# A change to a kernel

A Trainium2 kernel in Tile. Each change is traced through the code before it is run; then its result is given, and at the end why.

## The inputs

From the reference program:

~~~python
D_MODEL = 1024
BATCH = 1
SEQ = 256
DEPTH = 1
PLE_DIM = 256
SGU_CHUNK = 128
SGU_GROUPS = 8
SGU_WIDTH = D_MODEL
SGU_GROUP_DIM = SGU_WIDTH // SGU_GROUPS
ATT_HEADS = 16
HEAD_DIM = 64
ATT_WIDTH = ATT_HEADS * HEAD_DIM
MOBA_BLOCK = 256
MOBA_TOPK = 3
Q_CHUNK = 64
REL_BUCKETS = 32
REL_MAX_DIST = 1024
D_FF = 4 * D_MODEL
EPS = 1e-6
SPLITS = (SGU_WIDTH, SGU_WIDTH, ATT_WIDTH, ATT_WIDTH, ATT_WIDTH, D_MODEL, D_MODEL)
IN_COLS = sum(SPLITS)
_gather_blocks = jax.vmap(jax.vmap(lambda blocks, idx: blocks[idx]))
SSD_HEAD_DIM = 64
D_SSD = D_MODEL
SSD_HEADS = D_SSD // SSD_HEAD_DIM
SSD_GROUPS = 2
SSD_STATE = 128
CONV_K = 4
SSD_CHUNK = 128
CONV_CH = D_SSD + 2 * SSD_GROUPS * SSD_STATE
ATTN_HEAD_DIM = 64
D_ATTN = D_MODEL
ATTN_Q_HEADS = D_ATTN // ATTN_HEAD_DIM
ATTN_KV_HEADS = 2
Q_PER_KV = ATTN_Q_HEADS // ATTN_KV_HEADS
D_KV = ATTN_KV_HEADS * ATTN_HEAD_DIM
WINDOW = 128
ATTN_SCALE = ATTN_HEAD_DIM ** -0.5
D_MIX = D_SSD + D_ATTN
MOE_GROUPS = 8
TOP_K = 2
def setup_inputs(seed=0):
    out = dict(first_inputs(seed))
    for name, value in second_inputs(seed + 1).items():
        if name != "x":
            out[name + "_2"] = value
    return out
def setup_inputs(seed=0):
    import zlib
    import numpy as np
    out = dict(_drawn_inputs(seed))
    spreads = {}
    factors = {'ln_v_g': 3.988,
     'ln_v_b': 6.666,
     'norm_ple_g': 5.083,
     'conv_b_2': 2.727,
     'd_skip_2': 6.491,
     'ssd_norm_2': 3.778,
     'attn_sinks_2': 5.111,
     'attn_norm_2': 2.793,
     'norm_ffn_2': 4.178,
     'norm_final_2': 2.818}
    for name, (base, spread) in spreads.items():
        noise = np.random.default_rng([zlib.crc32(name.encode()), seed]).standard_normal(out[name].shape)
        drawn = base * np.exp(spread * noise) if base else spread * noise
        out[name] = __import__('jax').numpy.asarray(drawn.astype(out[name].dtype))
    for name, factor in factors.items():
        out[name] = (out[name] * factor).astype(out[name].dtype)
    return out
~~~

## The kernel

This version passes the check below. Parts that the changes do not touch are left out, as marked.

~~~python
from contextlib import ExitStack
from itertools import islice
import concourse.bass as bass
import concourse.tile as tile
from concourse import mybir
from concourse._compat import with_exitstack
from concourse.masks import make_identity
F32 = mybir.dt.float32
F32R = mybir.dt.float32r
I32 = mybir.dt.int32
AF = mybir.ActivationFunctionType
OP = mybir.AluOpType
AX = mybir.AxisListType
PSUM = bass.MemoryType.PSUM
DRAM = bass.MemoryType.DRAM
P = 128
S = 256
NT = 2
D = 1024
KD = D // P
EPS = 1e-6
NEG = -1e30
H = 16
HD = 64
BUCKETS = 32
BIASW = 384
@with_exitstack
def mega(ctx, tc, a, out, dbg=None):
    nc = tc.nc
    a = {n: (v[0] if v.shape[0] == 1 and len(v.shape) > 1 else v) for n, v in a.items()}
    dbg = dbg or {}
    def dump(name, t):
        if name in dbg:
            nc.gpsimd.dma_start(dbg[name], t)
    def pool(stack, name, bufs=1, **kw):
        return stack.enter_context(tc.tile_pool(name=name, bufs=bufs, **kw))
    cst = pool(ctx, "cst")
    rawp = pool(ctx, "rawp", bufs=4)
    wp = pool(ctx, "wp", bufs=6)
    act = pool(ctx, "act")
    gp = pool(ctx, "gp", bufs=2)
    tt = pool(ctx, "tt")
    sm = pool(ctx, "sm", bufs=4)
    drp = pool(ctx, "drp", space=DRAM)
    acc = pool(ctx, "acc", bufs=5, space=PSUM)
    mm = pool(ctx, "mm", bufs=3, space=PSUM)
    def fence(ins, on):
        if on is not None:
            tc.add_manual_dep(ins.ins, on.ins.name, mybir.DependencyInfo(
                mybir.DependencyClass.NoSync, mybir.DependencyReason.DATA), reason="the other one goes first")
    last_pow, last_copy, sqs = [None], [None, None], {}
    def row(ap, n, name, p=gp, tag="g", eng=None):
        t = p.tile([P, n], F32, tag=tag, name=name)
        x = (eng or nc.gpsimd).dma_start(t, bass.AP(tensor=ap.tensor, offset=ap.offset, ap=[[0, P], [1, n]]))
        if p is cst or name in ("g_ln", "b_ln"):
            fence(x, last_pow[0])
        return t
    xres = act.tile([P, NT, D], F32, name="xres")
# ... lines 59 to 61 left out
    ident = cst.tile([P, P], F32, name="ident")
    make_identity(nc, ident)
    negh = cst.tile([P, 1], F32, name="negh")
    nc.gpsimd.memset(negh, -0.5)
    ones = cst.tile([P, P], F32, name="ones")
    nc.gpsimd.memset(ones, 1.0)
    tri = cst.tile([P, P], F32, name="tri")
    nc.gpsimd.affine_select(tri, ones, [[1, P]], OP.is_ge, 0.0, base=0, channel_multiplier=-1)
    gtm = cst.tile([P, P], F32, name="gtm")
    nc.gpsimd.affine_select(gtm, ones, [[-1, P]], OP.is_gt, 0.0, base=0, channel_multiplier=1)
    ltm = cst.tile([P, P], F32, name="ltm")
    nc.gpsimd.affine_select(ltm, ones, [[1, P]], OP.is_gt, 0.0, base=0, channel_multiplier=-1)
    ring, after, between, begun = [], [], [], []
    last_load = [None]
    def load(ap, shape, **kw):
        if ring:
            ring.append(ring.pop(0))
            raw = ring[-1][:, :shape[0] * shape[1]].rearrange("p (a b) -> p a b", a=shape[0])
        else:
            raw = rawp.tile([P] + shape, F32, tag="raw", name="raw")
        last_load[0] = nc.sync.dma_start(raw, ap, **kw)
        for _ in range(2 if begun and between else 0):
            nc.sync.dma_start(*between.pop(0))
        return raw
    def split(raw, shape, buf=None):
        hi, lo = buf or [wp.tile([P] + shape, F32R, tag="w" + x, name="w" + x) for x in ("hi", "lo")]
        both = [nc.scalar.copy(hi, raw), nc.vector.tensor_tensor(lo, raw, hi.bitcast(F32), op=OP.subtract)]
        on = after.pop() if after else None
        for x in both:
            fence(x, on)
        return hi, lo
    def mm3(ps, l, r, lsel, rsel, first, last):
        nc.tensor.matmul(ps, l[0][lsel], r[0][rsel], start=first, stop=False)
        nc.tensor.matmul(ps, l[0][lsel], r[1][rsel], start=False, stop=False)
        nc.tensor.matmul(ps, l[1][lsel], r[0][rsel], start=False, stop=last)
    def rms(src, dst, gain, n=D, inplace=False):
        ss = sm.tile([P, 1], F32, tag="ss", name="ss")
        sq = gp.tile([P, D], F32, tag="xn", name="sq") if inplace else dst
        nc.scalar.activation(sq, src, AF.Square, accum_out=ss)
        nc.vector.tensor_scalar(ss, ss, 1.0 / n, EPS, op0=OP.mult, op1=OP.add)
        rs = sm.tile([P, 1], F32, tag="rs", name="rs")
        last_pow[0] = nc.gpsimd.tensor_tensor(rs, ss, negh, op=OP.pow)
        nc.vector.scalar_tensor_tensor(dst, src, rs, gain, op0=OP.mult, op1=OP.mult)
    def split_ps(hi, lo, ps, scale=None):
        if scale is None:
            last_copy[0] = nc.scalar.copy(hi, ps)
            last_copy[1] = nc.vector.tensor_tensor(lo, ps, hi.bitcast(F32), op=OP.subtract)
            return last_copy[1]
        else:
            nc.scalar.mul(hi, ps, scale)
            nc.vector.scalar_tensor_tensor(lo, ps, scale, hi.bitcast(F32), op0=OP.mult, op1=OP.subtract)
    def to_t(src, hl, t, k0=0, n=KD, pp=(mm, "mm"), scale=None):
        for q in range(0, n, 4):
            w = min(4, n - q)
            ps = pp[0].tile([P, 4, P], F32, tag=pp[1], name="tps")
            for i in range(w):
                nc.tensor.transpose(ps[:, i, :], src[:, (q + i) * P:(q + i + 1) * P], ident)
            sl = (slice(None), slice(k0 + q, k0 + q + w), slice(t * P, (t + 1) * P))
            split_ps(hl[0][sl], hl[1][sl], ps[:, :w, :], scale)
    def hl_tile(p, shape, name):
        return (p.tile(shape, F32R, name=name + "hi", tag=name + "hi"),
                p.tile(shape, F32R, name=name + "lo", tag=name + "lo"))
    ts = lambda t: slice(t * P, (t + 1) * P)
    al = slice(None)
    def block_a(*args, **kw):
        for _ in steps_a(*args, **kw):
            pass
    def block_b(*args):
        for _ in steps_b(*args):
            pass
    def steps_a(hT, w, n0s, evac, spare=()):
# ... lines 133 to 140 left out
        for t in range(NT):
            for n, n0 in enumerate(n0s):
                ps = mm.tile([P, 512], F32, tag="mm", name="pa")
# ... lines 144 to 150 left out
    def steps_b(hT, ap, evac):
        raw = load(ap, [KD, 2 * P])
        ps = mm.tile([P, 2, S], F32, tag="mm", name="pb")
        for j in range(2):
            wt = split(raw[:, :, j * P:(j + 1) * P], [KD, P])
            for k in range(KD):
                mm3(ps[:, j, :], wt, hT, (al, k, al), (al, k, al), k == 0, k == KD - 1)
                if j == 1 and k == KD - 1:
                    evac(ps)
                yield 0.33
    def weave(crit, fill):
        with tc.manual_schedule(engines={mybir.EngineType.PE}):
            clock, wait = 0.0, [0.0] * len(crit)
            crit = list(crit)
            fine = lambda x: x() if callable(x) else x <= clock
            while fill or any(crit):
                for i, g in enumerate(crit):
                    if g and fine(wait[i]):
                        with soon():
                            r = next(g, None)
# ... lines 171 to 176 left out
                else:
# ... lines 178 to 182 left out
                    else:
                        clock = min([x for g, x in zip(crit, wait) if g and not callable(x)] or [clock])
    def rows_of(w, order=None):
        v = w.rearrange("(k p) n -> p k n", p=P)
        raw = None
        for kk in order or range(w.shape[0] // P):
            if kk % 2 == 0:
                raw = load(v[:, kk:kk + 2, :], [2, D])
            yield split(raw[:, kk % 2, :], [D])
    def accs(p=None, tag="acc"):
        p = p or acc
        return [[p.tile([P, 512], F32, tag=tag, name="po") for _ in range(2)] for _ in range(NT)]
    def row_mm(ps, l, wt, k, t, first, last, ns=range(2)):
        for n in ns:
            mm3(ps[t][n], l, wt, (al, k, ts(t)), (al, slice(n * 512, n * 512 + 512)), first, last)
# ... lines 198 to 200 left out
        held = []
# ... lines 202 to 215 left out
    def wide(name):
        return tuple(tt.tile([P, KD, S], F32R, tag=name + x, name=name + x) for x in ("hi", "lo"))
    hT = wide("hT")
    def normed(t, gain):
        xn = gp.tile([P, D], F32, tag="xn", name="xn")
        rms(xres[:, t, :], xn, gain)
        return xn
    cols = lambda n: slice(n * 512, (n + 1) * 512)
    def mean_sq(ss, n=D, eps=EPS):
        ms = sm.tile([P, 1], F32, tag="ss", name="ms")
        nc.vector.tensor_scalar(ms, ss[:, 0:1], 1.0 / n, eps, op0=OP.mult, op1=OP.add)
        nc.vector.scalar_tensor_tensor(ms, ss[:, 1:2], 1.0 / n, ms, op0=OP.mult, op1=OP.add)
        return ms
    def inv_root(ms):
        rs = sm.tile([P, 1], F32, tag="rs", name="rs")
        last_pow[0] = nc.gpsimd.tensor_tensor(rs, ms, negh, op=OP.pow)
        return rs
    def scaled(dst, src, rs, gain):
        for n in range(2):
            nc.vector.scalar_tensor_tensor(dst[:, cols(n)], src[:, cols(n)], rs, gain[:, cols(n)], op0=OP.mult, op1=OP.mult)
    def soon_t(xn, t):
        with soon():
            to_t(xn, hT, t, pp=(acc, "acc"))
    def add_res(t, n, ps):
        nc.vector.tensor_tensor(xres[:, t, cols(n)], xres[:, t, cols(n)], ps, op=OP.add)
    ps = acc.tile([P, 4, P], F32, tag="acc", name="warm")
# ... lines 242 to 251 left out
    def now():
        for f in later:
            f()
        later.clear()
# ... lines 256 to 258 left out
    qT = bp.tile([P, H // 2, S], F32, name="qT")
    kT = bp.tile([P, H // 2, S], F32, name="kT")
    vat = tt.tile([P, NT, D], F32, tag="atTlo", name="vat")
    w_in = a["w_in"]
    w_in_v = w_in.rearrange("(k p) n -> p k n", p=P)
    vs = bp.tile([P, NT, D], F32, name="vs")
    us = bp.tile([P, NT, D], F32, name="us")
    def bias():
        rbt = bp.tile([64, H], F32, name="rbt")
        nc.vector.memset(rbt[32:64, :], NEG)
        fence(nc.gpsimd.dma_start(rbt[0:BUCKETS, :], a["rel_bias"]), last_pow[0])
        hot = tp.tile([BUCKETS + 1, BIASW], F32, tag="s", name="hot")
        fence(nc.gpsimd.dma_start(hot, a["hot"]), last_pow[0])
        pbias = acc.tile([P, 512], F32, tag="acc", name="pbias")
        nc.tensor.matmul(pbias[:H, :BIASW], rbt[:BUCKETS + 1, :], hot, start=True, stop=True)
        brow = tp.tile([H, BIASW], F32, tag="pT", name="brow")
        nc.vector.tensor_copy(brow, pbias[:H, :BIASW])
        L, R = BIASW - 1, 16
        bdr = drp.tile([H, R, L], F32, name="bdr")
# ... lines 278 to 281 left out
    def spatial():
        wsg = gp.tile([P, 8, P], F32, tag="xn", name="wsg")
        nc.scalar.dma_start(wsg, a["w_sgu_spatial"].rearrange("g t s -> t g s"))
        for q in range(2):
            ps = acc.tile([P, 4, P], F32, tag="acc", name="wps")
            for i in range(4):
                nc.tensor.transpose(ps[:, i, :], wsg[:, 4 * q + i, :], ident)
            nc.vector.tensor_tensor(wsT[:, 4 * q:4 * q + 4, :], ps, tri[:, None, :].to_broadcast([P, 4, P]), op=OP.mult)
    W = bp.tile([P, H, S], F32, name="W")
    wsT = bp.tile([P, 8, P], F32, name="wsT")
# ... lines 292 to 298 left out
    bsr = tp.tile([8, P], F32, tag="sg", name="bsr")
    fence(nc.gpsimd.dma_start(bsr, a["b_sgu_spatial"]), last_pow[0])
    ps = acc.tile([P, 512], F32, tag="acc", name="bps")
    nc.tensor.transpose(ps[:, :8], bsr, ident[:8, :8])
    bsg = bp.tile([P, 8], F32, name="bsg")
# ... lines 304 to 306 left out
    for t in range(NT):
        st = sm.tile([P, 2, 6], F32, tag="st", name="st")
        for i in range(2):
            nc.vector.bn_stats(st[:, i, :], vs[:, t, i * 512:(i + 1) * 512])
        mv = sm.tile([P, 2], F32, tag="mv", name="mv")
        nc.vector.bn_aggr(mv, st)
        ve = sm.tile([P, 1], F32, tag="ss", name="ve")
        nc.vector.tensor_scalar(ve, mv[:, 1:2], EPS, None, op0=OP.add)
        rs = sm.tile([P, 1], F32, tag="rs", name="rs")
# ... lines 316 to 319 left out
        for q in range(2):
            ps = acc.tile([P, 4, P], F32, tag="acc", name="sps")
# ... lines 322 to 333 left out
    def ahead(gen):
        with soon():
            return next(gen, 0)
    def qk(i):
        for dst, n0 in ((qT, 2048), (kT, 3072)):
            yield from steps_b(hT, w_in_v[:, :, n0 + i * 256:n0 + (i + 1) * 256],
                               lambda ps: nc.vector.tensor_copy(dst[:, 2 * i:2 * i + 2, :], ps))
# ... lines 341 to 343 left out
    yb = tt.tile([P, NT, D], F32, tag="atThi", name="yb")
    lsum = bp.tile([P, NT, H], F32, name="lsum")
# ... lines 346 to 348 left out
    def attention():
        def scores(t, j0):
            kn = P * (t + 1)
            psc = [acc.tile([P, 2, S], F32, tag="acc", name="psc") for _ in range(2)]
# ... lines 353 to 357 left out
            for i in range(2):
                h0 = 2 * j0 + i
                s = tp.tile([P, 2, S], F32, name="s")
# ... lines 361 to 363 left out
                nm = sm.tile([P, 2], F32, tag="nm", name="nm")
# ... lines 365 to 371 left out
        def turn(t, s):
            pt = acc.tile([P, 4, P], F32, tag="acc", name="pt")
            for jj in range(2):
                for kt in range(t + 1):
                    nc.tensor.transpose(pt[:, jj * (t + 1) + kt, :], s[:, jj, ts(kt)], ident)
            pT = tp.tile([P, 4, P], F32, name="pT")
            nc.scalar.copy(pT[:, :2 * (t + 1), :], pt[:, :2 * (t + 1), :])
            return pT
        todo = [(t, half, jq) for half in range(2) for t in range(NT) for jq in range(2)]
        ss = scores(0, 0)
        yield 0.9, 3.5
        for u, (t, half, jq) in enumerate(todo):
            if jq == 0:
                pav = acc.tile([P, 8, HD], F32, tag="acc", name="pav")
# ... lines 386 to 401 left out
            if jq == 1:
                hs = slice(half * 8, half * 8 + 8)
                ri = sm.tile([P, 8], F32, tag="ri", name="ri")
# ... lines 405 to 410 left out
    sgb = bp.tile([P, NT, D], F32, tag="vs", name="sgb")
    def join(t, n):
        sl = cols(n)
        if ("y", t, n) in done and ("b", t, n) in done and ("m", t, n) not in done:
            done.add(("m", t, n))
            nc.vector.scalar_tensor_tensor(yb[:, t, sl], sgb[:, t, sl], 1.0, yb[:, t, sl], op0=OP.add, op1=OP.mult)
        if ("m", t, n) in done and ("a", t, n) in done:
            nc.vector.tensor_tensor(us[:, t, sl], us[:, t, sl], yb[:, t, sl], op=OP.add)
            done.add(("s", t, n))
    def gates():
# ... lines 421 to 424 left out
            def gate_b(n, t, ps):
                nc.scalar.activation(sgb[:, t, cols(i)], ps, AF.Tanh, scale=0.5)
                done.add(("b", t, i))
                with soon():
                    join(t, i)
            yield from steps_a(hT, w_in, [6144 + i * 512], gate_b)
        for i in range(2):
            def gate_a(n, t, ps):
                sg = tp.tile([P, 512], F32, name="sg")
                with soon():
                    nc.scalar.activation(sg, ps, AF.Tanh, scale=0.5)
                    nc.vector.scalar_tensor_tensor(us[:, t, cols(i)], sg, 1.0, us[:, t, cols(i)], op0=OP.add, op1=OP.mult)
                    done.add(("a", t, i))
                    join(t, i)
# ... lines 439 to 443 left out
    def merged():
        for n in range(2):
            for t in range(NT):
                yield 0.0, lambda: ("s", t, n) in done and ("a", t, 1) in done
                yield 0.0, 2.5
                to_t(us[:, t, cols(n)], hT, t, 4 * n, 4, pp=((mm, "mm"), (acc, "acc"))[t], scale=0.5)
                done.add(("t", t, n))
                yield 0.45, 0.5
# ... lines 452 to 458 left out
    prj = fp.tile([P, NT, D], F32, name="prj", bufs=1)
    g_ffn = row(a["norm_ffn_g"], D, "g_ffn")
    def add_norm(gain, first=None):
        cur = {}
        def done(t, n, ps):
            add_res(t, n, ps)
            if n == 0:
                cur[t] = gp.tile([P, D], F32, tag="xn", name="xn"), sm.tile([P, 2], F32, tag="sh", name="sh")
# ... lines 467 to 478 left out
    pin = fp.tile([P, NT, 256], F32, name="pin", bufs=1)
    nc.scalar.dma_start(pin, a["p"][0].rearrange("(t q) d -> q t d", q=P))
    pTs = (fp.tile([P, 2, S], F32R, name="pThi", bufs=1), fp.tile([P, 2, S], F32R, name="pTlo", bufs=1))
# ... lines 482 to 487 left out
    for t in range(NT):
        for n in range(2):
            sl = slice(n * 512, (n + 1) * 512)
            ps = mm.tile([P, 512], F32, tag="mm", name="ppj")
# ... lines 492 to 502 left out
    cbr = cst.tile([12, P], F32, name="cbr")
    fence(nc.gpsimd.dma_start(cbr, a["conv_b_2"].rearrange("(c p) -> c p", p=P)), last_pow[0])
    mW = cst.tile([P, S], F32, name="mW")
# ... lines 506 to 509 left out
    NB = 16
    acts = {}
    ff2_rows = rows_of(a["w_ff2"])
    def ff1(b):
        hl = [fp.tile([P, 2, S], F32R, name="ah" + x, bufs=3) for x in ("hi", "lo")]
        def evac(ps):
            with soon() if b == NB - 1 else ExitStack():
                r = fp.tile([P, 2, S], F32, name="r")
                nc.scalar.activation(r, ps, AF.Relu)
                nc.vector.tensor_tensor(r, r, r, op=OP.mult)
                split_ps(hl[0], hl[1], r)
        block_b(hT, w1v[:, :, b * 256:(b + 1) * 256], evac)
        acts[b] = hl
# ... lines 523 to 528 left out
    held = []
# ... lines 530 to 541 left out
    def rows(t, b, ns):
        for l, wt, k, bb in held:
            if bb == b:
                row_mm(po, l, wt, k, t, False, b == NB - 1 and k == 1, ns=ns)
# ... lines 546 to 562 left out
    def spare(name):
        return [tt.tile([P, 2, 2, 512], F32R, tag="atT" + x, name=name + x) for x in ("hi", "lo")]
    tail, rms_last = {}, {}
    def ple(n, t, ps):
        sl = cols(n)
        sg = fp.tile([P, 512], F32, name="sg2")
        nc.scalar.activation(sg, ps, AF.Tanh, scale=0.5)
        with soon():
# ... lines 571 to 573 left out
            if n == 0:
                tail[t] = (gp.tile([P, D], F32, tag="xn", name="xn"), sm.tile([P, 2], F32, tag="sh", name="sh"),
                           sm.tile([P, 2], F32, tag="sh", name="sy"))
# ... lines 577 to 598 left out
    cwr = rawp.tile([4, 1536], F32, tag="raw", name="cwr")
    nc.gpsimd.dma_start(cwr, a["conv_w_2"])
    cwT = cp.tile([P, 12, 4], F32, name="cwT")
    cbT = cp.tile([P, 12], F32, name="cbT")
    ps = mm.tile([P, 512], F32, tag="mm", name="cps")
# ... lines 604 to 610 left out
    zs = cp.tile([P, NT, D], F32, name="zs")
    def silu2(n, t, ps):
        z = zs[:, t, n * 512:(n + 1) * 512]
        nc.scalar.activation(z, ps, AF.Tanh, scale=0.5)
        nc.vector.scalar_tensor_tensor(z, z, 1.0, ps, op0=OP.add, op1=OP.mult)
# ... lines 616 to 619 left out
    k2T = cp.tile([P, S], F32, name="k2T")
    v2 = cp.tile([P, NT, P], F32, name="v2")
    dtx = cp.tile([P, NT, H], F32, name="dtx")
    raw = load(w2i[:, :, 3600:3728], [KD, P])
    rawv = rawp.tile([P, KD, 144], F32, tag="raw", name="rawv")
# ... lines 625 to 627 left out
    ps = mm.tile([P, 512], F32, tag="mm", name="pk2")
# ... lines 629 to 632 left out
    for t in range(NT):
        ps = mm.tile([P, 512], F32, tag="mm", name="pv2")
# ... lines 635 to 638 left out
    sp = lambda n: cp.tile([P, NT, H], F32, name=n)
# ... lines 640 to 653 left out
    q2T = [cq.tile([P, 4, S], F32, tag="big", name="q2T", bufs=4) for _ in range(2)]
    def q_block(i):
        raw = rawp.tile([P, KD, 2, P], F32, tag="raw", name="raw")
# ... lines 657 to 659 left out
        ps = mm.tile([P, 2, S], F32, tag="mm", name="pq2")
        for j in range(2):
            hi = wp.tile([P, KD, P], F32R, tag="whi", name="whi")
            lo = wp.tile([P, KD, P], F32R, tag="wlo", name="wlo")
# ... lines 664 to 679 left out
    def window_attention():
        per_t = {}
        def scores(t, jq):
            kn = P * (t + 1)
            c0 = P * (1 - t)
            if jq == 0:
                per_t[t] = cq.tile([P, 2, 8], F32, name="nma"), cq.tile([P, 2, 8], F32, name="ls2")
            nma, ls2 = per_t[t]
            psc = [acc.tile([P, 2, S], F32, tag="acc", name="psc2") for _ in range(2)]
# ... lines 689 to 694 left out
            for i in range(2):
                s = cq.tile([P, 2, S], F32, name="s2")
                nc.vector.scalar_tensor_tensor(s[:, :, :kn], psc[i][:, :, :kn], HD ** -0.5,
                                               mW[:, None, c0:c0 + kn].to_broadcast([P, 2, kn]), op0=OP.mult, op1=OP.add)
                mx = sm.tile([P, 2], F32, tag="nm", name="mx")
# ... lines 700 to 708 left out
        def turn(t, s):
            pt = acc.tile([P, 4, P], F32, tag="acc", name="pt2")
            for jj in range(2):
                for kt in range(t + 1):
                    nc.tensor.transpose(pt[:, jj * (t + 1) + kt, :], s[:, jj, ts(kt)], ident)
            pT = cq.tile([P, 4, P], F32, name="pT2")
            nc.scalar.copy(pT[:, :2 * (t + 1), :], pt[:, :2 * (t + 1), :])
            return pT
        todo = [(t, jq) for t in range(NT) for jq in range(4)]
        ss = scores(0, 0)
        yield 0.9, 4.38
        for u, (t, jq) in enumerate(todo):
            if jq == 0:
                pav = [acc.tile([P, 8, HD], F32, tag="acc", name="pav2") for _ in range(2)]
# ... lines 723 to 737 left out
            if jq == 3:
# ... lines 739 to 743 left out
                at = gp.tile([P, D], F32, tag="xn", name="at")
# ... lines 745 to 747 left out
                xn = gp.tile([P, D], F32, tag="xn", name="xn")
# ... lines 749 to 755 left out
    xbT = cp.tile([P, 12, S], F32, name="xbT")
    def xbc(i):
        def conv(ps):
            for j in range(2):
                c = 2 * i + j
                y = cq.tile([P, S], F32, tag="rr", name="cy")
                nc.scalar.activation(y, ps[:, j, :], AF.Identity, bias=cbT[:, c:c + 1], scale=cwT[:, c, 3:4])
                for sft in range(1, 4):
                    nc.vector.scalar_tensor_tensor(y[:, sft:], ps[:, j, :S - sft], cwT[:, c, 3 - sft:4 - sft],
                                                   y[:, sft:], op0=OP.mult, op1=OP.add)
                nc.scalar.activation(xbT[:, c, :], y, AF.Tanh)
                nc.vector.scalar_tensor_tensor(xbT[:, c, :], xbT[:, c, :], 1.0, y, op0=OP.add, op1=OP.mult)
            done.add(("xbc", i))
        yield from steps_b(hT, w2i[:, :, 1024 + i * 256:1024 + (i + 1) * 256], conv)
    g_ssd = row(a["ssd_norm_2"], D, "g_ssd")
    stT = cp.tile([P, 2, 512], F32, name="stT")
    def ssd(c):
        yield 0.0, lambda: ("xbc", 3) in done and (c == 0 or "at" in done)
        yield 0.0, 9.75
        xsA = cq.tile([P, D], F32, tag="big", name="xsA", bufs=4)
        for q in range(2):
            ps = mm.tile([P, 4, P], F32, tag="mm", name="xps")
# ... lines 778 to 780 left out
        xdt = cq.tile([P, D], F32, tag="big", name="xdt", bufs=4)
        nc.vector.tensor_tensor(hv(xdt), hv(xsA), hb(dt_[:, c, :]), op=OP.mult)
        yield 0.9, 0.0
        cbm = cq.tile([P, 2, P], F32, name="cbm", bufs=1)
        ps = mm.tile([P, 512], F32, tag="mm", name="pcb")
# ... lines 786 to 789 left out
        ps = mm.tile([P, 512], F32, tag="mm", name="pac")
        nc.tensor.matmul(ps[:, :H], tri if c else gtm, av[:, c, :], start=True, stop=True)
        edc = cq.tile([P, H], F32, name="edc")
# ... lines 793 to 796 left out
        def segments(g):
            mts = []
            for q in range(2):
                h0 = 8 * g + 4 * q
                rr = cq.tile([P, 4, P], F32, name="rr")
                nc.gpsimd.tensor_tensor(rr, tri[:, None, :].to_broadcast([P, 4, P]), hb(av[:, c, h0:h0 + 4], P),
                                        op=OP.mult)
                mt = cq.tile([P, 4, P], F32, name="mt", bufs=4)
                ps = mm.tile([P, 4, P], F32, tag="mm", name="pseg")
# ... lines 806 to 812 left out
        for g in range(2):
            gs = slice(g * 512, (g + 1) * 512)
            ps = mm.tile([P, 8, HD], F32, tag="mm", name="pyd")
# ... lines 816 to 822 left out
        if c == 0:
            ba = cq.tile([P, 2, P], F32, name="ba", bufs=1)
            ps = mm.tile([P, 4, P], F32, tag="mm", name="pba")
# ... lines 826 to 830 left out
            for g in range(2):
                ps = mm.tile([P, 512], F32, tag="mm", name="pst")
# ... lines 833 to 835 left out
        else:
            yield 0.9, lambda: "st" in done
            for g in range(2):
                gs = slice(g * 512, (g + 1) * 512)
                po2 = mm.tile([P, 8, HD], F32, tag="mm", name="pyo")
                nc.tensor.matmul(po2, xbT[:, 10 + g, ts(c)], stT[:, g, :], start=True, stop=True)
                t2 = cq.tile([P, 8, HD], F32, tag="rr", name="t2")
# ... lines 843 to 847 left out
        ss = sm.tile([P, 2], F32, tag="ss2", name="ss2")
        sq = gp.tile([P, D], F32, tag="xn", name="sq")
# ... lines 850 to 853 left out
        rs = sm.tile([P, 2], F32, tag="rs2", name="rs2")
# ... lines 855 to 861 left out
    def fill2():
        for i in range(1, 4):
            yield from q_block(i)
        for i in (4, 5, 0, 1, 2, 3):
            yield from xbc(i)
        yield from steps_a(hT, w2, [512], lambda n, t, ps: silu2(1, t, ps))
        done.add("z")
        while "at" not in done:
            yield 0
        yield from islice(wo2, 8)
    wo2 = out_proj([hT, atT], a["w_out_2"], lambda *x: router(*x), order=list(range(8, 16)) + list(range(8)))
    weave([window_attention(), ssd(0), ssd(1)], fill2())
    b3.close()
    NG, NE, F, GS = 8, 8, 512, 64
    rawm = pool(ctx, "rawm", bufs=5)
    mp = pool(ctx, "mp")
    mq = pool(ctx, "mq", bufs=2)
    g_f2 = row(a["norm_ffn_2"], D, "g_f2")
    wr = mp.tile([P, KD, NG + NG * NE], F32, name="wr")
    nc.gpsimd.dma_start(wr[:, :, :NG], a["w_router_group_2"].rearrange("(p k) g -> p k g", k=KD))
    nc.gpsimd.dma_start(wr[:, :, NG:], a["w_router_expert_2"].rearrange("(p k) g -> p k g", k=KD))
    lg = mp.tile([P, NT, NG + NG * NE], F32, name="lg")
    tAT = {}
    rsq, last_tT = {}, [None]
    def router(t, n, ps):
        add_res(t, n, ps)
        if n == 0:
            rsq[t] = gp.tile([P, D], F32, tag="xn", name="xn"), sm.tile([P, 2], F32, tag="sh", name="sh")
# ... lines 890 to 893 left out
        if t == 0:
            tAT["A"] = mp.tile([P, NT, KD, P], F32, name="tA")
        tA = tAT["A"]
        tT = [mq.tile([P, 4, P], F32, tag="hid", name="tT") for _ in range(2)]
        by_k = lambda x: x.rearrange("q (p k) -> q k p", k=KD)
        for q in range(2):
            ks = slice(4 * q, 4 * q + 4)
            nc.vector.tensor_tensor(tA[:, t, ks], by_k(xres[:, t, :])[:, ks], by_k(g_f2)[:, ks], op=OP.mult)
            ps = mm.tile([P, 4, P], F32, tag="mm", name="tps")
            for i in range(4):
                nc.tensor.transpose(ps[:, i, :], tA[:, t, 4 * q + i, :], ident)
            last_tT[0] = nc.scalar.copy(tT[q], ps)
        rs = inv_root(mean_sq(ss))
        ps = mm.tile([P, 512], F32, tag="mm", name="plg")
# ... lines 908 to 913 left out
    tA = tAT["A"]
    dump("h1", xres)
    with soon():
        rdx = cst.tile([P, 8], F32, name="rdx")
        nc.gpsimd.iota(rdx, pattern=[[-1, 8]], base=8, channel_multiplier=0, allow_small_or_imprecise_dtypes=True)
        slot = mp.tile([P, P], F32, name="slot")
        nc.gpsimd.iota(slot, pattern=[[1, P]], base=0, channel_multiplier=0, allow_small_or_imprecise_dtypes=True)
        slot2 = mp.tile([P, P], F32, name="slot2")
        nc.gpsimd.iota(slot2, pattern=[[0, 2], [1, GS]], base=0, channel_multiplier=0, allow_small_or_imprecise_dtypes=True)
        r1 = lambda n: mp.tile([P, NT], F32, name=n)
        r8 = lambda n: mp.tile([P, NT, 8], F32, name=n)
        def first_max(x, mx, oh):
            nt = x.shape[1]
            b8 = lambda x: x[:, :, None].to_broadcast([P, nt, 8])
            nc.vector.tensor_reduce(mx, x, AX.X, OP.max)
            nc.vector.tensor_tensor(oh, x, b8(mx), op=OP.is_equal)
            nc.vector.tensor_tensor(oh, oh, rdx[:, None, :].to_broadcast([P, nt, 8]), op=OP.mult)
            m2 = sm.tile([P, nt], F32, tag="fm", name="fm")
            nc.vector.tensor_reduce(m2, oh, AX.X, OP.max)
            nc.vector.tensor_tensor(oh, oh, b8(m2), op=OP.is_equal)
        gm, G, tmp, rank, key0 = r1("gm"), r8("G"), r8("tmp"), r1("rank"), r1("key0")
        ranked = []
        for t in range(NT):
            tt_ = slice(t, t + 1)
            first_max(lg[:, tt_, :8], gm[:, tt_], G[:, tt_])
            ps = mm.tile([P, 512], F32, tag="mm", name="prk")
# ... lines 940 to 950 left out
    sel = mp.tile([P, NT, 8, 8], F32, name="sel")
    which = mp.tile([P, 8], I32, name="which")
    ovx = mp.tile([P, 3], I32, name="ovx")
    over, base = mp.tile([P, 8], F32, name="over"), mp.tile([P, 8], F32, name="base")
    manyx = mp.tile([P, 64], I32, name="manyx")
# ... lines 956 to 980 left out
    def plan():
        ps = mm.tile([P, 512], F32, tag="mm", name="pct")
        for t in range(NT):
            nc.tensor.matmul(ps[:, :8], ones, G[:, t, :], start=t == 0, stop=t == 1)
        c64 = lambda n: mp.tile([P, 8, 8], F32, name=n)
        col = lambda x: x[:, :, None].to_broadcast([P, 8, 8])
        lin = lambda x: x[:, None, :].to_broadcast([P, 8, 8])
        size = mp.tile([P, 8], F32, name="size")
        nc.vector.scalar_tensor_tensor(size, ps[:, :8], 16.0, rdx, op0=OP.mult, op1=OP.add)
        nc.vector.memset(size[:, 0:1], -1.0)
        gidx = mp.tile([P, 8], F32, name="gidx")
# ... lines 992 to 994 left out
        place = mp.tile([P, 8], F32, name="place")
# ... lines 996 to 1002 left out
        at_ = mp.tile([P, 8], F32, name="at_")
# ... lines 1004 to 1011 left out
    def beyond():
        b1 = lambda n, w=1: mp.tile([P, w], F32, name=n)
        r, at, ovi, off, mem = b1("bey_r", 8), b1("bey_at", 8), b1("ovi", 3), b1("bey_off"), r8("bey_mem")
# ... lines 1015 to 1044 left out
    def count():
        for t in range(NT):
            nc.vector.tensor_tensor(sel[:, t], keys_[:, t, :, None].to_broadcast([P, 8, 8]),
                                    osel[:, t, None, :].to_broadcast([P, 8, 8]), op=OP.mult)
        ps = mm.tile([P, 512], F32, tag="mm", name="pct")
        for t in range(NT):
            nc.tensor.matmul(ps[:, :64], ones, sel[:, t].rearrange("p g e -> p (g e)"), start=t == 0, stop=t == 1)
        nc.vector.tensor_copy(manyx, ps[:, :64])
    ev = lambda w: w.rearrange("e (p k) n -> p e k n", p=P)
    wg, wu, wd = ev(a["w_gate_2"]), ev(a["w_up_2"]), ev(a["w_down_2"])
    xgb = tuple(tt.tile([P, 2, KD, P], F32R, tag="hT" + x, name="xg" + x) for x in ("hi", "lo"))
    pairs = mp.tile([P, GS], F32, name="pairs")
    nc.vector.tensor_tensor(pairs, ident[:, :GS], ident[:, GS:], op=OP.add)
    def halves(hl, src):
        nc.scalar.copy(hl[:, :, 0], src)
        return nc.vector.tensor_tensor(hl[:, :, 1], src, hl[:, :, 0].bitcast(F32), op=OP.subtract)
    def two(x):
        return x.rearrange("p k (a b) -> p k a b", a=2)
    def prepare(keys, b, small, xgs, gws, v):
        oh = mq.tile([P, NT, P], F32, name="oh", bufs=1)
# ... lines 1065 to 1070 left out
        pss = [acc.tile([P, kn, w], F32, tag="acc", name="pgx") for _ in range(KD // kn)]
# ... lines 1072 to 1083 left out
        pgw = mm.tile([P, 512], F32, tag="mm", name="pgw")
        for t in range(NT):
            nc.tensor.matmul(pgw[:, :8], oh[:, t, :], wsel[:, t, :], start=t == 0, stop=t == 1)
        ps = acc.tile([P, 4, P], F32, tag="acc", name="poh")
# ... lines 1088 to 1090 left out
        gw = mq.tile([P, 8], F32, name="gw")
        nc.vector.tensor_copy(gw, pgw[:, :8])
        ohT = mq.tile([P, NT, P], F32R, name="ohT")
        nc.scalar.copy(ohT, ps[:, :NT, :])
        gws[v] = gw, ohT
        yield
    def value(ap, hi):
        ins, (n,) = nc.values_load_multi_w_load_instructions(
            ap, engines=(mybir.EngineType.SP,), min_val=0, max_val=hi, skip_runtime_bounds_check_because="a count or an index")
        for x in ins:
            fence(x, last_load[0])
        return n
    conds = {}
    def wanted(i):
        if i is None:
            return {}
        if i not in conds:
            conds[i] = {"cond": value(manyx[0:1, i:i + 1], S) > 0}
        return conds[i]
    def pass3(ps, x, w, k, wsel, first, last):
        mm3(ps, x, w, (al, k, al), wsel, first, last)
    def pass2(ps, x, w, k, wsel, first, last):
        nc.tensor.matmul(ps, x[0][:, k, :], w[0][wsel], start=first, stop=False)
        nc.tensor.matmul(ps, x[0][:, k, :], w[1][wsel], start=False, stop=last)
    def turned(hids, i, pp, gw, small, plain, hl=None):
        hl = hl or hl_tile(mp, [P, 4, P], "hidT")
        if small:
            ps = mm.tile([P, 2, 4, GS], F32, tag="mm", name="pht")
            for j, x in enumerate(pp):
                for q in range(4):
                    nc.tensor.matmul(ps[:, j, q, :], x[:, ts(q)], pairs, start=True, stop=True)
            yield AHEAD
            h = mp.tile([P, 4, GS], F32, tag="wr", name="hs")
# ... lines 1124 to 1126 left out
            yield
            n = 3 if plain else 4
            nc.scalar.copy(two(hl[0])[:, :n, 0], h[:, :n])
            yield
            nc.vector.tensor_tensor(two(hl[0])[:, :n, 1], h[:, :n], two(hl[0])[:, :n, 0].bitcast(F32), op=OP.subtract)
            hids[i] = h, hl
        else:
            ps = mm.tile([P, 4, P], F32, tag="mm", name="pht")
            for q in range(4):
                nc.tensor.transpose(ps[:, q, :], pp[0][:, ts(q)], ident)
            yield AHEAD
            last_copy[0] = nc.scalar.copy(hl[0], ps)
            yield
            nc.vector.tensor_tensor(hl[1], ps, hl[0].bitcast(F32), op=OP.subtract)
            hids[i] = None, hl
        yield
    ssf = mp.tile([P, NT, 2], F32, name="ssf")
    def squares(t, n, ps):
        nc.scalar.activation(ps, xres[:, t, cols(n)], AF.Square, accum_out=ssf[:, t, n:n + 1])
    def summed(pd, ohT, done=lambda *x: None):
        yg = (gp.tile([P, D], F32R, tag="xn", name="yghi"), gp.tile([P, D], F32R, tag="xn", name="yglo"))
        wait = []
        yield AHEAD - 1
        for n in range(2):
            split_ps(yg[0][:, cols(n)], yg[1][:, cols(n)], pd[n])
            yield
        for n in range(2):
            for t in range(NT):
                ps = acc.tile([P, 512], F32, tag="acc", name="psct")
                for i in range(2):
                    nc.tensor.matmul(ps, ohT[:, t, :], yg[i][:, cols(n)], start=i == 0, stop=i == 1)
                yield 2
                if wait:
                    wait.pop()()
                wait.append(lambda t=t, n=n, ps=ps: (add_res(t, n, ps), done(t, n, ps)))
        yield 2
        wait.pop()()
    AHEAD = 3
    def moe(keys, expert, visits, small=lambda g: False, skip=False, begin=(), on_the_way=iter(())):
        todo = [(v, g, e, es) for v, (g, es) in enumerate(visits) for e in es]
        n = len(todo)
        plain = lambda i: skip and small(todo[i][1]) and i < n - 2
        index = lambda i: todo[i][1] * NE + todo[i][2] if skip and i >= 3 else None
        order = []
        for i in range(n + 1):
            for kind in "gu" if i < n else "":
                order += [(i, kind, c) for c in range(4)]
            if i:
                order += [(i - 1, "d", c) for c in ((0, 1, 3, 2) if plain(i - 1) else range(4))]
        xgs, gws, where, raws, wts, sums, hids, pds, gus = {}, {}, {}, {}, {}, {}, {}, {}, {}
        steps = []
        def fetch(s):
            i, kind, c = order[s]
            v, g, e, es = todo[i]
            if i not in where:
                where[i] = expert(g, e)
            kw, r = wanted(index(i)), raws.get((i, kind, c // 2))
            if kind == "d":
                if i == n - 1:
                    r = load(wd[:, where[i], c:c + 1, :], [1, D], **kw)
                elif r is None:
                    r = raws[i, kind, c // 2] = load(wd[:, where[i], c // 2 * 2:c // 2 * 2 + 2, :], [2, D], **kw)
                if i < n - 1:
                    r = r[:, c % 2:c % 2 + 1, :]
                wts[s] = r if c == 3 and plain(i) else split(r, [1, D])
            else:
                if r is None:
                    r = raws[i, kind, c // 2] = load((wg if kind == "g" else wu)[:, where[i], c // 2 * 4:c // 2 * 4 + 4, :], [4, F], **kw)
                wts[s] = split(r[:, c % 2 * 2:c % 2 * 2 + 2, :], [2, F])
        def multiply(s):
            i, kind, c = order[s]
            v, g, e, es = todo[i]
            sm_, wt = small(g), wts.pop(s)
            mult = pass2 if sm_ else pass3
            if kind == "d":
                if e == es[0] and c == 0:
                    pds[v] = [acc.tile([P, 512], F32, tag="acc", name="pd") for _ in range(2)]
                if i not in hids:
                    finish(steps)
                h, hl = hids[i]
                for m in range(2):
                    if c == 3 and plain(i):
                        nc.tensor.matmul(pds[v][m][:GS, :], h[:, 3, :], wt[:, 0, cols(m)], start=False, stop=False)
                    else:
                        mult(pds[v][m], hl, wt, c, (al, 0, cols(m)), e == es[0] and c == 0,
                             e == es[-1] and c == (2 if plain(i) else 3))
                return
            if c == 0:
                sums[i, kind] = mm.tile([P, 512], F32, tag="mm", name="pgu")
            for k in range(2):
                mult(sums[i, kind], xgs[v], wt, 2 * c + k, (al, k, al), c + k == 0, c + k == 4)
        def copied(i, kind):
            v, g, e, es = todo[i]
            yield AHEAD - 1
            gw = gws[v][0][:, e:e + 1]
            ps = sums.pop((i, kind))
            if small(g):
                x = mq.tile([P, F], F32, tag="hid", name="gu")
                nc.scalar.copy(x, ps) if kind == "g" else nc.scalar.mul(x, ps, gw)
                gus.setdefault(i, []).append(x)
            elif kind == "g":
                x = mq.tile([P, F], F32, tag="hid", name="hid")
# ... lines 1229 to 1233 left out
        def follow(s):
            i, kind, c = order[s]
            v, g, e, es = todo[i]
            last = s + 1 == len(order) or order[s + 1][:2] != (i, kind)
            if kind in "gu":
                if last:
                    steps.append([1, copied(i, kind)])
                if kind == "u" and last and e == es[max(0, len(es) - 4)] and v + 1 < len(visits):
                    g2 = visits[v + 1][0]
                    steps.append([1, prepare(keys(g2), (v + 1) % 2, small(g2), xgs, gws, v + 1)])
                if i == 0 and kind == "u" and last:
                    finish(steps)
                    steps.append([1, turned(hids, 0, gus.pop(0), gws[v][0], small(g), plain(0))])
                return
            if i + 1 < n and (last if i + 2 < n else c == 1):
                g1 = todo[i + 1][1]
                hl = None
                if i + 2 == n:
                    finish(steps)
                    hl = [x[:, (todo[i + 1][0] + 1) % 2, :4] for x in xgb]
                x = turned(hids, i + 1, gus.pop(i + 1), None, small(g1), plain(i + 1), hl)
                steps.append([next(x), x])
            if last and e == es[-1] and i < n - 1:
                steps.append([1, summed(pds.pop(v), gws[v][1])])
        def finish(gens):
            for _, x in gens:
                for _ in x:
                    pass
            gens.clear()
        with soon():
            prep = prepare(keys(visits[0][0]), 0, small(visits[0][0]), xgs, gws, 0)
            while 0 not in xgs:
                next(prep)
            for f in begin[:2]:
                f()
        after[:] = [last_tT[0]] * 4 + [None] * 2 if skip else []
        ahead = 0
        with ExitStack() as fixed:
            for s in range(len(order)):
                while ahead < len(order) and ahead <= s + AHEAD:
                    fetch(ahead)
                    ahead += 1
                if s == 4:
                    after.clear()
                multiply(s)
                if s == 0:
                    with soon():
                        finish([[0, prep]])
                        for f in begin[2:]:
                            f()
                if skip and s == 8:
                    fixed.enter_context(tc.manual_schedule(engines={
                        mybir.EngineType.PE, mybir.EngineType.Activation, mybir.EngineType.DVE}))
                if s > 120:
                    next(on_the_way, None)
                for x in list(steps):
                    x[0] -= 1
                    if x[0] == 0:
                        r = next(x[1], steps)
                        if r is steps:
                            steps.remove(x)
                        else:
                            x[0] = r or 1
                follow(s)
            finish(steps)
        with soon():
            finish([[0, summed(pds.pop(len(visits) - 1), gws[len(visits) - 1][1], squares)]])
    for i in range(9):
        p = rawm if i % 2 or i > 6 else rawp
        ring.append(p.tile([P, 4 * F], F32, tag="raw", name="ring"))
    for x in ("hi", "lo"):
        ring.append(tt.tile([P, 4 * F], F32, tag="atT" + x, name="ring"))
    bases = {}
    def in_order(g, e):
        if g == 0:
            return e
        if g not in bases:
            bases[g] = value(which[0:1, g:g + 1], NG - 1)
        return bass.ds(bases[g] * NE + e, 1)
    every = list(range(NE))
    moe(lambda g: [(keys[:, t, g:g + 1] if g else key0[:, t:t + 1]) for t in range(NT)], in_order,
        [(0, every[:3])] + [(g, every[3 * (g == 0):]) for g in (1, 2, 3, 7, 4, 5, 6, 0)],
        small=lambda g: g < NG - 1, skip=True, begin=(plan, weights, count), on_the_way=beyond())
    flag = nc.values_load(ovx[0:1, 0:1], min_val=0, max_val=1, skip_runtime_bounds_check_because="it is 0 or 1")
    again = [nc.values_load(ovx[0:1, x:x + 1], engines=(mybir.EngineType.SP,), min_val=0, max_val=NG - 1,
                            skip_runtime_bounds_check_because="a group's index") for x in (1, 2)]
    with tc.If(flag > 0):
        moe(lambda x: [keyx[x][:, t:t + 1] for t in range(NT)], lambda x, e: bass.ds(again[x] * NE + e, 1),
# ... lines 1322 to 1324 left out
    for t in range(NT):
        xn = gp.tile([P, D], F32, tag="xn", name="xn")
# ... lines 1327 to 1330 left out
_INS = ['x', 'p', 'norm_mix_g', 'w_in', 'w_sgu_spatial', 'b_sgu_spatial', 'ln_v_g', 'ln_v_b', 'rel_bias', 'w_out',
# ... lines 1332 to 1335 left out
_EDGES = list(range(17)) + [21, 27, 35, 46, 59, 77, 99, 128, 166, 216]
def _bias_onehot():
    import numpy as np
    hot = np.zeros((BUCKETS + 1, BIASW), np.float32)
    for m in range(BIASW):
        dist = S - 1 - m
        b = BUCKETS if dist < 0 else max(i for i, e in enumerate(_EDGES) if e <= dist)
        hot[b, m] = 1.0
    return hot
def kernel(**inputs):
# ... lines 1346 to 1352 left out
    for name in _INS + ["hot"]:
# ... lines 1354 to 1358 left out
        args[name] = nc.dram_tensor(f"in_{name}_dram", arr.shape, _mybir.dt.from_np(arr.dtype), kind="ExternalInput").ap()
    o = nc.dram_tensor("out_0_dram", (1, S, D), F32, kind="ExternalOutput").ap()
# ... lines 1361 to 1365 left out
~~~

## The check

Each version is built for the chip and then run in the instruction-level simulator with its race detector on. The run must end, and the outputs must be finite and agree with the reference within bounds. A version can fail by a data race, a semaphore race, a deadlock, NaN or inf, wrong values, a read of memory that it has not written, or a refusal by the build. The simulator fills memory that was never written with NaN and refuses most reads of bytes that still belong to an earlier tile. Tile gives a tile its slot at its first write; tiles of one tag take their slots in the order in which the code first writes them, while other ready work may be reordered; a deadlock over slots is found when the kernel is built.

## Change 1, to the kernel above

~~~diff
--- before.py
+++ after.py
@@ -35,8 +35,9 @@
     def pool(stack, name, bufs=1, **kw):
         return stack.enter_context(tc.tile_pool(name=name, bufs=bufs, **kw))
     cst = pool(ctx, "cst")
-    rawp = pool(ctx, "rawp", bufs=4)
-    wp = pool(ctx, "wp", bufs=6)
+    wst = ExitStack()
+    rawp = pool(wst, "rawp", bufs=4, side="right")
+    wp = pool(wst, "wp", bufs=6, side="right")
     act = pool(ctx, "act")
     gp = pool(ctx, "gp", bufs=2)
     tt = pool(ctx, "tt")
@@ -911,6 +912,9 @@
         nc.vector.tensor_scalar(tA[:, t], tA[:, t], rs, None, op0=OP.mult)
     for _ in wo2:
         pass
+    wst.close()
+    rawr = pool(ctx, "rawr", bufs=4, side="right", reuse_waits="tile")
+    wq = pool(ctx, "wq", bufs=3, side="right", reuse_waits="tile")
     tA = tAT["A"]
     dump("h1", xres)
     with soon():
@@ -1165,7 +1169,7 @@
     def moe(keys, expert, visits, small=lambda g: False, skip=False, begin=(), on_the_way=iter(())):
         todo = [(v, g, e, es) for v, (g, es) in enumerate(visits) for e in es]
         n = len(todo)
-        plain = lambda i: skip and small(todo[i][1]) and i < n - 2
+        plain = lambda i: skip and small(todo[i][1]) and i % 2 and i < n - 2
         index = lambda i: todo[i][1] * NE + todo[i][2] if skip and i >= 3 else None
         order = []
         for i in range(n + 1):
@@ -1180,19 +1184,26 @@
             v, g, e, es = todo[i]
             if i not in where:
                 where[i] = expert(g, e)
-            kw, r = wanted(index(i)), raws.get((i, kind, c // 2))
-            if kind == "d":
-                if i == n - 1:
-                    r = load(wd[:, where[i], c:c + 1, :], [1, D], **kw)
-                elif r is None:
-                    r = raws[i, kind, c // 2] = load(wd[:, where[i], c // 2 * 2:c // 2 * 2 + 2, :], [2, D], **kw)
-                if i < n - 1:
-                    r = r[:, c % 2:c % 2 + 1, :]
-                wts[s] = r if c == 3 and plain(i) else split(r, [1, D])
+            if s in wts:
+                return
+            kw = wanted(index(i))
+            def both(r, m, q, n):
+                hl = [wq.tile([P, 2, q, n], F32R, tag="w" + x, name="w" + x) for x in ("hi", "lo")]
+                split(r.rearrange("p (m q) n -> p m q n", m=m), None, [x[:, :m] for x in hl])
+                for k in range(m):
+                    wts[s + k] = [x[:, k] for x in hl]
+            if kind != "d":
+                r = load((wg if kind == "g" else wu)[:, where[i], 2 * c:2 * c + 4, :], [4, F], **kw)
+                both(r, 2, 2, F)
+            elif i == n - 1:
+                both(load(wd[:, where[i], c:c + 1, :], [1, D], **kw), 1, 1, D)
+            elif c == 3:
+                r = load(wd[:, where[i], 2:4, :], [2, D], **kw)
+                wts[s], raws[i] = r[:, 1:2, :], r
+            elif c == 2 and plain(i):
+                both(raws.pop(i)[:, :1, :], 1, 1, D)
             else:
-                if r is None:
-                    r = raws[i, kind, c // 2] = load((wg if kind == "g" else wu)[:, where[i], c // 2 * 4:c // 2 * 4 + 4, :], [4, F], **kw)
-                wts[s] = split(r[:, c % 2 * 2:c % 2 * 2 + 2, :], [2, F])
+                both(load(wd[:, where[i], c:c + 2, :], [2, D], **kw), 2, 1, D)
         def multiply(s):
             i, kind, c = order[s]
             v, g, e, es = todo[i]
@@ -1266,7 +1277,7 @@
                 next(prep)
             for f in begin[:2]:
                 f()
-        after[:] = [last_tT[0]] * 4 + [None] * 2 if skip else []
+        after[:] = [last_tT[0]] * 2 + [None] if skip else []
         ahead = 0
         with ExitStack() as fixed:
             for s in range(len(order)):
@@ -1299,7 +1310,7 @@
         with soon():
             finish([[0, summed(pds.pop(len(visits) - 1), gws[len(visits) - 1][1], squares)]])
     for i in range(9):
-        p = rawm if i % 2 or i > 6 else rawp
+        p = rawm if i % 2 or i > 6 else rawr
         ring.append(p.tile([P, 4 * F], F32, tag="raw", name="ring"))
     for x in ("hi", "lo"):
         ring.append(tt.tile([P, 4 * F], F32, tag="atT" + x, name="ring"))
~~~

### Trace

1. The diff, hunk by hunk.
- Pools: `rawp` (4 bufs) and `wp` (6 bufs) move to the stack `wst`, with `side="right"`.
- After `wo2` is drained: `wst.close()`; new `rawr` (bufs=4) and `wq` (bufs=3), both right, `reuse_waits="tile"`.
- `plain`: gains `i % 2`, so only odd experts take the raw fourth chunk.
- `fetch`: one load and one hi/lo pair now serves two steps, through `both`, in `wq` tiles `[P, 2, q, n]`, tags `whi`/`wlo`; the last expert's down rows still go one chunk at a time.
- `after`: six entries become three.
- `ring`: the four `rawp` tiles become `rawr` tiles.

2. Space. Old: `raw` 8 KiB x 4 = 32 KiB and `whi`+`wlo` 4 KiB x 6 x 2 = 48 KiB. New: `rawr` 4 x 8 KiB = 32 KiB, and a `wq` tile is 2*2*512*4 = 8 KiB, x 3 x 2 = 48 KiB. There is no growth.

3. Is a closed pool still used? After the close, `load` takes `ring` tiles since `ring` is filled before `moe`, and `split` in `both` gets `buf`, so `wp.tile` is not reached. `cwr`, `rawv` and `q_block` come earlier. The printed lines show no later use; `weights` and `beyond` are partly left out.

4. Shapes and names in `both`. For g/u, c=0: rows `2*c:2*c+4` = 0:4, `[P,4,512]` becomes `[P,2,2,512]`; `wts[s]` and `wts[s+1]` are `[P,2,512]`, matching `(al, k, al)`. At c=2 rows are 4:8. For d with m=2: `[P,2,1,1024]`, each half `[P,1,1024]`, matching `(al, 0, cols(m))`. `fetch(s+1)` finds `s in wts`, since `multiply(s+1)` comes later. These shapes close.

5. Plain order 0,1,3,2. c=0 loads rows 0:2 for two steps. c=3 loads 2:4, keeps row 1 raw and sets `raws[i] = r`; c=2 then pops it and splits row 0. Non-plain order 0,1,2,3, for i < n-1: c=2 reaches the `else` and serves c=3 too. Is `turned` consistent for an even small expert? `n = 4`, so all four chunks get hi and lo halves, and c=3 goes through `pass2`; the stop falls on c=3. Values hold.

6. `after` pops from the end: None for the first pair, then `last_tT` for two pairs. Formerly None covered steps 0 and 1 and the fence covered steps 2 to 5. The coverage in steps is the same.

7. Ring lifetime. A raw c=3 row is read three steps after its load; at most three loads follow it before that multiply is traced, against 11 ring tiles. This closes.

8. Are three `wq` slots enough? At iteration s, `fetch` runs up to s+3 before `multiply(s)`. With pairs, if s+3 begins a pair, the live tiles are (s+3,s+4), (s+1,s+2) and (s-1,s): three. The reused one covers s-3,s-2, already multiplied. With a plain expert: pair A at p0,p1, raw p2, single B at p3, pair C at p4,p5; C is fetched at s=p1 with A and B live, three. The middle of the run closes.

9. The tail. The order ends with (n-2,d,0..3), then (n-1,d,0..3); call these q0..q7. i=n-2 is not plain, so q0,q1 use tile A and q2,q3 tile B. For i=n-1, `both(load(wd[:, where[i], c:c + 1, :], [1, D], **kw), 1, 1, D)` takes a fresh full slot per chunk: E0, E1, E2, E3.
- s=q1 fetches E0: A, B, E0.
- s=q2 fetches E1: A is finished.
- s=q3 fetches E2: its slot must come from B, whose last matmuls are `multiply(q3)`, traced right after. Those need `hids[n-2]`, which was made earlier, and nothing that ACT traces later. PE proceeds, B is freed and E2 continues.
- s=q4 fetches E3 (len-1 = q4+3): E0, E1 and E2 hold all three slots. E3 needs E0 back, and E0's readers are the matmuls of `multiply(q4)`.

10. Does `multiply(q4)` need anything behind E3's copy? It needs `hids[n-1]`. `follow(q1)` (i+2 == n, c == 1) creates `turned(n-1)`, whose first `next` traces the `pht` matmuls and returns AHEAD = 3. The counter goes to 2 at q2 and 1 at q3. At q4 `multiply` comes before the counter loop, so `if i not in hids: finish(steps)` traces the rest of `turned` there. Group 0 is small, so that rest includes `nc.scalar.copy(two(hl[0])[:, :n, 0], h[:, :n])` on ACT and a `nc.vector.tensor_tensor` on DVE into the same `hl[0]`. Both are traced after `fetch(q7)` put E3's `nc.scalar.copy(hi, raw)` and `nc.vector.tensor_tensor(lo, ...)` on those engines.

11. Can ACT run the later copy first? From s == 8 `fixed` holds `tc.manual_schedule` over PE, Activation and DVE until after the loop and `finish(steps)`, when `skip` is true, as in the first `moe`. That keeps those engines in code order; neither `fetch` nor this `finish` lies within `soon()`. The Trainium skill also states that ScalarE and VectorE queues are strict FIFO. So E3's copy stands before the `hidT` copy on ACT.

12. The cycle: E3's copy waits for a `whi` slot; the slot waits for E0's matmuls at q4; they wait for `hl` of expert n-1; that copy sits behind E3's copy on ACT. DVE has the same cycle through `wlo`. Formerly `wp` had six 4 KiB slots per tag and the four single chunks fitted, so the same code order was harmless. Experts other than the last have eight g/u steps between `turned` and their d steps, so they escape.

13. The second `moe` under `tc.If` has `skip` False and no fixed order, so ready ACT work may go ahead there; it adds nothing earlier.

14. Weighing: the arithmetic, shapes, ring and space hold. The tail of the first `moe` asks for a fourth live weight tile from three slots, with its release depending on work queued behind the request on a fixed-order engine. The cycle does not depend on timing, so the forecast is a deadlock over slots, most likely found at the build. The residual doubt is how strictly `manual_schedule` holds ACT and DVE to code order.

Verdict before the run: it deadlocks (chance of passing: 10 in 100).

### Result

The version deadlocked.

~~~text
DeadlockException: Deadlock detected!
Tile whi_13305 (needed by I-13307, InstTensorCopy from kernel.py::89) is waiting for a slot of tag 'whi' (without tag= or offset=, a tile's tag is its name) of pool 'wq' (bufs=3); all of that tag's slots are held by whi_13267, whi_13287, whi_13296.
If the tiles on a line above must be live at the same time, raise bufs= for their tag or give some of them another tag.
  line 1372, in kernel: with _tile.TileContext(nc, schedule_with_timeline_sim=True) as tc:
~~~

## Trying a fix

Steps 9 to 12 found it: `whi_13305` is E3, and `whi_13267`, `whi_13287`, `whi_13296` are E0 to E2 in the 3 slots of `wq`. The last expert's down rows must occupy two slots, so its single-chunk branch goes and pairs serve it too.

~~~diff
--- before.py
+++ after.py
@@ -1196,6 +1196,4 @@
                 r = load((wg if kind == "g" else wu)[:, where[i], 2 * c:2 * c + 4, :], [4, F], **kw)
                 both(r, 2, 2, F)
-            elif i == n - 1:
-                both(load(wd[:, where[i], c:c + 1, :], [1, D], **kw), 1, 1, D)
             elif c == 3:
                 r = load(wd[:, where[i], 2:4, :], [2, D], **kw)
~~~

Expert n-1 is never plain, so c=0 and c=2 reach the `else` and fill two steps each. The first pair joins A and B at q1; the second, fetched at q3, takes A's slot, whose matmuls ended in code at q1. No fourth tile is live, and space is unchanged. The tail loads grow to 8 KiB, which each ring tile holds. A fault in left-out lines or in the new right-side pools could still show. Chance of passing: 85 in 100.

The patched version passed the check.

The pass confirms that two pair tiles let the tail through; it does not test each tile count, and the patched version was not run on a chip. The patch cures the fault and gives up only the last expert's single-chunk down loads and splits, in both `moe` calls through the shared `fetch`. "must occupy two slots" is too strict: by step 9's count three fit, since a tile may wait for B's matmuls.

## Why change 1 failed

A request for a slot may wait only for uses that do not depend on work placed behind that request on an engine held in code order. The slot limit comes from the pool's `bufs`, the order from `tc.manual_schedule` and the code. Before the change six 4 KiB slots per tag took the four single chunks, so the late `finish(steps)` did no harm; it still stands in the patched version.

On a chip. The build stops while the instructions are being ordered, so no program exists and nothing reaches a chip.

The trace in hindsight. The forecast was right, and steps 9 to 12 decided it. One name in step 11 is wrong: for the last expert `follow` gives `turned` slices of `xgb` as `hl`, so the ACT copy does not write a `hidT` tile; the cycle is the same. Step 3 rests partly on left-out lines of `weights` and `beyond`; the pass of the patched version supports it for the check. Step 14's doubt about how strictly `manual_schedule` holds code order is settled as far as the build goes, which found the slot deadlock on `whi`. The `wlo` cycle of step 12 is likely but not named by the message. No second fault showed when the patched version ran.

To carry over. When weight tiles are made larger and their slots fewer, count live tiles in the tail too, where single chunks may each take a full slot; check that the matmul that frees a slot does not depend on work traced after the request on an engine held in code order.
